# A change to a kernel

A Trainium2 kernel in raw Bass. Each change is traced through the code before it is run; then its result is given, and at the end why.

## The inputs

From the reference program:

~~~python
D_MODEL = 1024
BATCH = 1
SEQ = 256
DEPTH = 1
MLSTM_HEADS = 4
MLSTM_HEAD_DIM = D_MODEL // 8
MLSTM_WIDTH = MLSTM_HEADS * MLSTM_HEAD_DIM
HGRN_HEADS = 4
HGRN_HEAD_DIM = D_MODEL // 8
HGRN_WIDTH = HGRN_HEADS * HGRN_HEAD_DIM
MIX_WIDTH = MLSTM_WIDTH + HGRN_WIDTH
CONV_WIDTH = 4
MLSTM_CHUNK = 64
HGRN_CHUNK = 16
D_FF = ((8 * D_MODEL // 3 + 255) // 256) * 256
FFN_RESIDUAL_WEIGHT = 0.5
EPS = 1e-6
N_MOD = 9
M_NEG = -1e30
PROJ_SPLITS = [MLSTM_WIDTH, MLSTM_WIDTH, MLSTM_WIDTH, MLSTM_WIDTH, 2 * MLSTM_HEADS,
               HGRN_WIDTH, HGRN_WIDTH, HGRN_WIDTH, HGRN_WIDTH]
PROJ_WIDTH = sum(PROJ_SPLITS)
PROJ_IDX = list(np.cumsum(PROJ_SPLITS)[:-1])
CHUNK = 64
Q_BLOCK = 128
FOX_HEADS = 8
FOX_HEAD_DIM = 64
FOX_WIDTH = FOX_HEADS * FOX_HEAD_DIM
RWKV_HEADS = 8
RWKV_HEAD_DIM = 64
RWKV_WIDTH = RWKV_HEADS * RWKV_HEAD_DIM
W_LORA = 64
A_LORA = 64
G_LORA = 128
GN_EPS = 64e-5
PEER_HEADS = 8
PEER_N_KEYS = 128
PEER_N_EXPERTS = PEER_N_KEYS * PEER_N_KEYS
def setup_inputs(seed=0):
    out = dict(first_inputs(seed))
    for name, value in second_inputs(seed + 1).items():
        if name != "x":
            out[name + "_2"] = value
    return out
def setup_inputs(seed=0):
    import zlib
    import numpy as np
    out = dict(_drawn_inputs(seed))
    spreads = {}
    factors = {'ffn1_pre_g': 3.673,
     'ffn1_post_g': 4.79,
     'mix_post_g': 2.893,
     'mlstm_conv_b': 8.0,
     'mlstm_norm_g': 3.788,
     'hgrn_norm_g': 3.726,
     'ffn2_pre_g': 4.123,
     'ffn2_post_g': 5.045,
     'fox_f_bias_2': 35.128,
     'rwkv_w2_2': 8.0,
     'rwkv_k_k_2': 44.794,
     'rwkv_k_a_2': 4.348,
     'rwkv_ln_g_2': 5.377,
     'rwkv_ln_b_2': 45.225,
     'ln1_b_2': 3.945,
     'ln2_b_2': 5.685}
    for name, (base, spread) in spreads.items():
        noise = np.random.default_rng([zlib.crc32(name.encode()), seed]).standard_normal(out[name].shape)
        drawn = base * np.exp(spread * noise) if base else spread * noise
        out[name] = __import__('jax').numpy.asarray(drawn.astype(out[name].dtype))
    for name, factor in factors.items():
        out[name] = (out[name] * factor).astype(out[name].dtype)
    return out
~~~

## The kernel

This version passes the check below. Parts that the changes do not touch are left out, as marked.

~~~python
from contextlib import ExitStack
import concourse.bass as bass
import numpy as np
from concourse import mybir
ALU = mybir.AluOpType
ACT = mybir.ActivationFunctionType
F32 = mybir.dt.float32
F32R = mybir.dt.float32r
FP16 = mybir.dt.float16
U32 = mybir.dt.uint32
AX_X = mybir.AxisListType.X
P = 128
S, D, F = 256, 1024, 2816
TT, KT, FT = S // P, D // P, F // P
N_MOD = 9
# ... lines 16 to 77 left out
    at, where = 0, {}
# ... lines 79 to 82 left out
class Count:
    def __init__(self):
        self.n, self.term = 0, None
    def at(self, n):
        return n if self.term is None else self.term + n
class Banks:
    def __init__(self, banks, done, free):
        self.banks, self.done, self.free = banks, done, free
        self.filled, self.emptied = Count(), Count()
    def take(self, pe):
# ... lines 93 to 95 left out
        return self.banks[(c.n - 1) % 4]
# ... lines 97 to 102 left out
    def get(self, eng):
        c = self.emptied
        eng.wait_ge(self.done, c.at(c.n + 1))
        c.n += 1
        return self.banks[(c.n - 1) % 4]
    def through(self, eng):
        c = self.emptied
        eng.wait_ge(self.free, c.at(c.n + 4))
def loop(eng, total, unroll, body, counts):
    passes = total // unroll
    if passes > 1:
        starts = [c.n for c, _ in counts]
# ... lines 115 to 126 left out
def program(nc, dram, out, where):
    ctx = ExitStack()
    with ctx:
        sems = {}
        stream = dram["stream"]
        def sem(name):
            if name not in sems:
                sems[name] = ctx.enter_context(nc.semaphore(name))
            return sems[name]
        def sb(name, shape, dt=F32):
            return ctx.enter_context(nc.sbuf_tensor(name, shape, dt))
        sizes = {"arena3": FT * S, "arena4": 6 * D, "arena5": 7 * D, "arena1": N_MOD * D, "arena2": 6 * D}
        shared = {"ring": SLOTS * CHUNK, "yT": KT * S, "yb": TT * D, "field": sum(sizes.values()), "tiny": 512}
# ... lines 140 to 142 left out
        ring_flat_r, yT_r, yb_r, arena1_r, arena2_r, arena3_r, arena4_r, arena5_r, tiny_r = [
            rounded[name] for name in ("ring", "yT", "yb", "arena1", "arena2", "arena3", "arena4", "arena5", "tiny")]
        ring_flat, yT_flat, yb, field, tiny = [sb(name, [P, n]) for name, n in shared.items()]
# ... lines 146 to 149 left out
        yb = yb[:, :].rearrange("p (t d) -> p t d", t=TT)
# ... lines 151 to 154 left out
        n_const = max(b for _, b in where["const"].values())
# ... lines 156 to 159 left out
        n_cols = max(b for _, b in where["cols"].values())
# ... lines 161 to 164 left out
        xh = sb("xh", [P, TT, D])
        small = sb("small", [P, 512])
        banks = [ctx.enter_context(nc.psum_tensor(f"bank{i}", [P, 512], F32)) for i in range(8)]
        A = Banks(banks[:4], sem("act_bank_filled"), sem("act_bank_free"))
        V = Banks(banks[4:], sem("dve_bank_filled"), sem("dve_bank_free"))
        mod = arena1[:, :].rearrange("p (m d) -> p m d", m=N_MOD)
# ... lines 171 to 175 left out
        def halves(*places):
            return [arena[:, at:at + HALF] for arena, at in places]
        top_slots = {
            "ffn": [halves((arena4_r, 2048), (arena4_r, 3072)), halves((arena4_r, 4096), (arena4_r, 5120)),
                    halves((arena2_r, 0), (arena2_r, 1024))],
            "mix": [halves((arena5_r, 0), (arena5_r, 1024)), halves((arena5_r, 2048), (arena5_r, 3072)),
                    None, halves((arena2_r, 0), (arena2_r, 1024))],
            "mix2": [halves((arena2_r, 3072), (arena2_r, 4096)), halves((arena2_r, 5120), (arena4_r, 5120))],
# ... lines 184 to 187 left out
            "peer": [halves((arena3_r, 0), (arena3_r, 1024)), halves((arena3_r, 2048), (arena3_r, 3072))]}
        own_at = {"mix": ((arena2, arena2_r, 3072), halves((arena2_r, 5120), (arena5_r, 5632))),
                  "ffn2": ((arena5, arena5_r, 0), top_slots["ffn"][0]),
                  "mix2": ((arena2, arena2_r, 2048), halves((arena2_r, 4096), (arena4_r, 1024))),
                  "peer": ((arena5, arena5_r, 4096), top_slots["peer"][0])}
        def own_chunk(tag):
            (place, place_r, at), tops = own_at[tag]
            return place[:, at:at + CHUNK], place_r[:, at:at + CHUNK], tops
        def top_slot(stage, i):
            if stage in ("w_out", "w_o"):
                return top_slots[stage][i]
            special = {("mix", 15): 3, ("ffn", FT + FT // 2 - 1): 2}
            return top_slots[stage][special.get((stage, i), i % 2)]
        hT_top = arena5_r[:, 0:FT * S].rearrange("p (f s) -> p f s", s=S)
        act_junk = arena4[:, 0:D]
# ... lines 203 to 212 left out
        def v(ins):
            v_steps.n += 1
            ins.then_inc(sem("dve_step"), 1)
            nc.vector.wait_ge(sem("dve_step"), v_steps.at(v_steps.n))
        def a(ins):
            a_steps.n += 1
            ins.then_inc(sem("act_step"), 1)
            nc.scalar.wait_ge(sem("act_step"), a_steps.at(a_steps.n))
        def next_chunk(pe):
            g = chunks.n
            n = 16 * (g // SLOTS + 1)
            pe.wait_ge(landed[g % SLOTS], n if chunks.term is None else chunks.term * (16 // SLOTS) + n)
# ... lines 225 to 237 left out
        def top_chunk_act(act, gap=0):
            g = top_chunks.n
            n = 16 * (g // SLOTS + 1)
            act.wait_ge(landed[g % SLOTS], n if top_chunks.term is None else top_chunks.term * (16 // SLOTS) + n)
# ... lines 242 to 246 left out
        def rest_chunk_dve(dve, parts=range(2)):
# ... lines 248 to 252 left out
            for i in parts:
                top = slot_of("dve")[i]
                half = slice(i * HALF, (i + 1) * HALF)
                done = 2 * c.n - 1 + i
                dve.wait_ge(sem("weight_top_ready"), done if c.term is None else c.term * 2 + done)
# ... lines 258 to 270 left out
        def own_top_act(act, tag):
            whole, _, tops = own_chunk(tag)
            act.wait_ge(sem(f"own_landed_{tag}"), 16)
            for i, top in enumerate(tops):
                nc.scalar.copy(top, whole[:, i * HALF:(i + 1) * HALF]).then_inc(sem(f"own_top_{tag}"), 1)
        def own_rest_pool(pool, tag):
            whole, rest, tops = own_chunk(tag)
            for i, top in enumerate(tops):
                half = slice(i * HALF, (i + 1) * HALF)
                pool.wait_ge(sem(f"own_top_{tag}"), i + 1)
                nc.gpsimd.tensor_tensor(rest[:, half], whole[:, half], top.bitcast(F32), ALU.subtract
                                        ).then_inc(sem(f"own_split_{tag}"), 1)
        def split_dve(top, rest, x):
            v(nc.vector.tensor_copy(top, x))
            return nc.vector.tensor_tensor(rest, x, top.bitcast(F32), ALU.subtract)
        def three_passes(pe, bank, stays, moves, start, stop):
            (s_top, s_rest), (m_top, m_rest) = stays, moves
            first = pe.matmul(bank, s_top, m_top, start=start, stop=False)
            pe.matmul(bank, s_top, m_rest, start=False, stop=False)
            return first, pe.matmul(bank, s_rest, m_top, start=False, stop=stop)
        def root_act(n):
            roots["act"] += 1
            nc.scalar.wait_ge(root_asked, roots["act"])
            nc.scalar.activation(small[:, 64:64 + n], small[:, 0:n], ACT.Sqrt).then_inc(root_done, 1)
        def rstd_dve(dst, ss, n, scale, eps, meanwhile=None):
            roots["dve"] += 1
            nc.vector.tensor_scalar(small[:, 0:n], ss, scale, eps, ALU.mult, ALU.add).then_inc(root_asked, 1)
            if meanwhile is not None:
                meanwhile()
            nc.vector.wait_ge(root_done, roots["dve"])
            v(nc.vector.reciprocal(dst, small[:, 64:64 + n]))
        eps_col, ln_eps_col = small[:, 496:497], small[:, 497:498]
        bank_roots, norm_roots, halves_added = ({"dve": 0, "act": 0} for _ in range(3))
        BY_TOKEN, BY_HALF = [[1, 2], [3, 4]], [[1, 3], [2, 4]]
        def root_table_act():
            nc.scalar.activation(small[:, 502:503], eps_col, ACT.Sqrt)
        def bank_root_act(act, end, t, need):
            for n in range(2):
                act.wait_ge(V.done, end - 4 + need[t][n])
                ins = nc.scalar.activation(act_junk[:, n * 512:(n + 1) * 512], V.banks[(end - 4 + 2 * t + n) % 4][:, :], ACT.Square,
                                           accum_out=small[:, 384 + 2 * t + n:385 + 2 * t + n])
            a(ins)
            a(nc.scalar.activation(small[:, 380 + t:381 + t], small[:, 384 + 2 * t:385 + 2 * t], ACT.Identity, bias=eps_col, scale=1.0 / D))
            nc.scalar.activation(small[:, 388 + t:389 + t], small[:, 385 + 2 * t:386 + 2 * t], ACT.Sqrt, bias=small[:, 380 + t:381 + t],
                                 scale=1.0 / D).then_inc(sem("bank_root"), 1)
        def norm_root_act(act, t, ready, value):
            act.wait_ge(ready, value)
            a(nc.scalar.activation(act_junk, xh[:, t, :], ACT.Square, accum_out=small[:, 394 + t:395 + t]))
            nc.scalar.activation(small[:, 396 + t:397 + t], small[:, 394 + t:395 + t], ACT.Sqrt, bias=eps_col,
                                 scale=1.0 / D).then_inc(sem("norm_root"), 1)
        def inverse_root_dve(t):
            norm_roots["dve"] += 1
            nc.vector.wait_ge(sem("norm_root"), norm_roots["dve"])
            v(nc.vector.reciprocal(small[:, 398 + t:399 + t], small[:, 396 + t:397 + t]))
            return small[:, 398 + t:399 + t]
        def scaled_dve(t, sc):
            rstd = inverse_root_dve(t)
            v(nc.vector.scalar_tensor_tensor(yb[:, t, :], xh[:, t, :], rstd, mod[:, sc, :], ALU.mult, ALU.mult))
        def ahead_dve(dve, t, sc, tag):
            dve.wait_ge(sem(f"sum_{tag}"), t + 1)
            nc.vector.tensor_tensor(yb[:, t, :], xh[:, t, :], mod[:, sc, :], ALU.mult)
        def normed_dve(t, sh, tag):
            rstd = inverse_root_dve(t)
            for n in range(2):
# ... lines 335 to 354 stand in the diff
                halves_added["act"] += 1
                act.wait_ge(sem("half_added"), halves_added["act"])
                total = small[:, 400 + 2 * t:402 + 2 * t]
                a(nc.scalar.activation(act_junk[:, 0:512], xh[:, t, n * 512:(n + 1) * 512], ACT.Identity,
                                       accum_out=total[:, n:n + 1]))
                if n == 0:
                    a(nc.scalar.activation(small[:, 404 + t:405 + t], total[:, 0:1], ACT.Identity, scale=-1.0 / D))
                else:
                    less = small[:, 406 + t:407 + t]
                    means["act"] += 1
                    nc.scalar.activation(less, total[:, 1:2], ACT.Identity, bias=small[:, 404 + t:405 + t], scale=-1.0 / D
                                         ).then_inc(sem("mean_known"), 1)
                    act.wait_ge(sem("mean_known"), means["act"])
                    a(nc.scalar.activation(act_junk, xh[:, t, :], ACT.Square, bias=less,
                                           accum_out=small[:, 394 + t:395 + t]))
                    nc.scalar.activation(small[:, 396 + t:397 + t], small[:, 394 + t:395 + t], ACT.Sqrt,
                                         bias=ln_eps_col, scale=1.0 / D).then_inc(sem("norm_root"), 1)
        def layer_sum_dve(dve, t, n, first, need):
            at = slice(n * 512, (n + 1) * 512)
            dve.wait_ge(V.done, first + need[t][n])
            nc.vector.scalar_tensor_tensor(xh[:, t, at], xh[:, t, at], ALPHA, V.banks[(first + 2 * t + n) % 4][:, :],
                                           ALU.mult, ALU.add).then_inc(sem("half_added"), 1)
            halves_added["dve"] += 1
            V.emptied.n += 1
        def centred_dve(dve, t, gain):
            means["dve"] += 1
            dve.wait_ge(sem("mean_known"), means["dve"])
            nc.vector.scalar_tensor_tensor(yb[:, t, :], xh[:, t, :], small[:, 406 + t:407 + t], gain, ALU.add, ALU.mult)
        def layer_out_dve(t, shift, tag):
            rstd = inverse_root_dve(t)
            for n in range(2):
                at = slice(n * 512, (n + 1) * 512)
                nc.vector.scalar_tensor_tensor(xh[:, t, at], yb[:, t, at], rstd, shift[:, at], ALU.mult, ALU.add
                                               ).then_inc(sem(f"y_{tag}"), 1)
        def layer_banks_free_dve(dve):
# ... lines 390 to 415 stand in the diff
            for t in range(TT):
                busy_pe(pe, A, WAITED[tag][t])
                for k in range(0, KT, 4):
                    pe.wait_ge(sem(ready or f"y_{tag}"), 2 * t + k // 4 + 1 if tag in IN_HALVES else t + 1)
                    bank = A.take(pe)
                    for j in range(4):
                        ins = pe.transpose(bank[:, j * P:(j + 1) * P], src[:, t, (k + j) * P:(k + j + 1) * P],
                                           ident)
                    ins.then_inc(A.done, 1)
            if WAITED[tag][2]:
                busy_pe(pe, V, WAITED[tag][2])
        def turn_split_act(act, tokens=range(TT)):
            for t in tokens:
                for k in range(0, KT, 4):
                    bank = A.get(act)
                    nc.scalar.copy(y_top[:, t, k:k + 4, :], bank[:, :].rearrange("p (j s) -> p j s", j=4)
                                   ).then_inc(sem("y_top_ready"), 1)
        turns = Count()
        def turn_split_dve(dve, first_bank, parts=range(2 * TT)):
            for i in parts:
                t, k = i // 2, i % 2 * 4
                turns.n += 1
                dve.wait_ge(sem("y_top_ready"), turns.n)
                bank = A.banks[(first_bank + i) % 4]
                nc.vector.tensor_tensor(y_rest[:, t, k:k + 4, :], bank[:, :].rearrange("p (j s) -> p j s", j=4),
                                        y_top[:, t, k:k + 4, :].bitcast(F32), ALU.subtract).then_inc(A.free, 1)
        def moving_pe(pe, queue, k_tiles=KT, src=None):
            src = yT if src is None else src
# ... lines 444 to 454 left out
        def staying_pe(pe, queue, src=None):
            src = yT if src is None else src
# ... lines 457 to 488 left out
        def own_split_pe(pe, queue, tag):
            turned = turned_at[tag] + 8
            _, rest, tops = own_chunk(tag)
# ... lines 492 to 496 left out
            for j in range(2):
                for k in range(KT):
                    if j == 0 and k == KT // 2:
                        pe.wait_ge(A.free, turned)
                    at = slice(j * P, (j + 1) * P)
                    _, last = three_passes(pe, bank[:, j * S:(j + 1) * S].rearrange("p (t s) -> p t s", t=TT),
# ... lines 503 to 505 left out
        def output_pe(pe, stage, tag):
            chunk_at[stage] = chunks.n
            split_stage("pe", stage)
            four = [V.take(pe) for _ in range(4)]
# ... lines 510 to 539 left out
        BEHIND = {"ffn1": (10, 11), "mix": (16, 17)}
# ... lines 541 to 556 left out
        def first_sum_pe(pe, bank, tile, queue=A):
            pe.matmul(bank[:, :], cst("ones"), partial(tile), start=True, stop=True).then_inc(queue.done, 1)
        def first_turn_pe(pe, bank, i):
            t, k = i % 2, i // 2 * 4
            pe.wait_ge(sem("y_ffn1"), i + 1)
            for j in range(4):
                ins = pe.transpose(bank[:, j * P:(j + 1) * P], yb[:, t, (k + j) * P:(k + j + 1) * P], ident)
# ... lines 564 to 615 left out
        def first_turn_act(act, i):
            t, k = i % 2, i // 2 * 4
            act.wait_ge(V.done, FIRST_TURNS[i] + 1)
            bank = V.banks[FIRST_TURNS[i] % 4]
            nc.scalar.copy(y_top[:, t, k:k + 4, :], bank[:, :].rearrange("p (j s) -> p j s", j=4)
                           ).then_inc(sem("y_top_ready"), 1)
        def ada_act(act):
# ... lines 623 to 627 left out
            for tile in FIRST_ROWS[:2]:
                ada_groups_act(act, tile)
                ada_sum_act(act, tile)
                mark(f"row{tile}", A.free, 4 + A.emptied.n)
# ... lines 632 to 639 left out
        def ada_dve(dve):
# ... lines 641 to 646 left out
            for n, tile in enumerate(FIRST_ROWS[:2]):
                at = slice(n * 512, (n + 1) * 512)
                await_mark(dve, f"row{tile}")
                ins = nc.vector.scalar_tensor_tensor(mod[:, SC1, at], mod[:, SC1, at], 1.0, gains[:, 0, at], ALU.add, ALU.mult)
# ... lines 651 to 653 left out
            for n in range(2):
                bank = V.get(dve)
                at = slice(n * 512, (n + 1) * 512)
                for t in range(TT):
                    ins = nc.vector.scalar_tensor_tensor(yb[:, t, at], bank[:, :], 1.0 / 32, yb[:, t, at], ALU.mult, ALU.add
                                                         ).then_inc(sem("y_ffn1"), 1)
                dve.wait_ge(sem("y_ffn1"), 2 * n + 2)
                nc.vector.memset(small[:, 510:511], 0.0).then_inc(V.free, 1)
# ... lines 662 to 680 left out
        def late_groups_act(act, where):
            A.through(act)
            ada_groups_act(act, BEHIND[where][1])
        def ada_behind_sums_act(act, where):
            for tile in BEHIND[where]:
                ada_sum_act(act, tile)
            mark(f"rows_behind_{where}", A.free, 4 + A.emptied.n)
        def ada_rest_dve(dve):
            await_mark(dve, "hosted_rows")
            dve.wait_ge(sem("gains_in"), 32)
            nc.vector.scalar_tensor_tensor(mod[:, SC2, :], mod[:, SC2, :], 1.0, gains[:, 2, :], ALU.add, ALU.mult)
            nc.vector.scalar_tensor_tensor(mod[:, G1, :], mod[:, G1, :], 0.5, gains[:, 1, :], ALU.mult, ALU.mult
                                           ).then_inc(sem("rows_scaled"), 1)
            dve.wait_ge(sem("rows_scaled"), 1)
        def late_gate_dve(dve, g, weight, gain, where):
            await_mark(dve, f"rows_behind_{where}")
            dve.wait_ge(sem("late_gains_in"), 16)
            v(nc.vector.scalar_tensor_tensor(mod[:, g, :], mod[:, g, :], weight, gains[:, gain, :], ALU.mult, ALU.mult))
# ... lines 699 to 730 left out
        def first_tile_pe(pe, queue):
# ... lines 732 to 735 left out
            for half in range(2):
# ... lines 737 to 742 left out
                for j in range(2):
                    at = slice(j * P, (j + 1) * P)
# ... lines 745 to 751 left out
        def ffn_pe(pe, tag):
# ... lines 753 to 755 left out
            else:
                split_stage_behind_own("pe", "ffn")
                turn_pe(pe, yb, tag)
                ada_groups_pe(pe, BEHIND["mix"][1])
# ... lines 760 to 772 left out
            if tag == "ffn2":
                ada_behind_sums_pe(pe, "mix")
            four = [V.take(pe), V.take(pe)]
            def down_part(w, g, t):
                tokens = slice(t * P, (t + 1) * P)
                for k in range(2):
                    f = 2 * g + k
                    pe.wait_ge(sem(f"hidden_{tag}"), f + 1)
                    for n in range(2):
                        outs = slice(n * 512, (n + 1) * 512)
# ... lines 783 to 820 left out
        def ffn_act(act, tag):
            if tag == "ffn2":
                turn_split_act(act, (1,))
                late_groups_act(act, "mix")
            filled = Count()
            filled.n = V_seen[tag]
            def gate(g, j):
# ... lines 828 to 833 left out
                nc.scalar.activation(sgate[:, (filled.n - 1) % 4, :], V.banks[(filled.n - 1) % 4][:, 0:S],
                                     ACT.Silu).then_inc(sem("gate_ready"), 1)
            if tag == "ffn1":
# ... lines 837 to 845 left out
                for i in range(FT + 1, FT + FT // 2 - 1):
                    top_of_tile_act(act, i)
                    if i - 2 >= FT and i - 2 in SUM_BEHIND:
                        row_sum_act(act, SUM_BEHIND[i - 2])
                        mark("hosted_rows", A.free, 4 + A.emptied.n)
                act.wait_ge(sem("rows_scaled"), 1)
                top_chunk_act(act, 2)
                own_top_act(act, "mix")
                root_table_act()
                bank_root_act(act, V_end[tag], 0, BY_TOKEN)
                norm_root_act(act, 0, sem("sum_mix"), 1)
                bank_root_act(act, V_end[tag], 1, BY_TOKEN)
# ... lines 858 to 861 left out
                tops_behind_own_act("mix", "mix")
            else:
                loop(act, FT, 4, gate, [(filled, 4), (top_chunks, 4), (weight_splits["act"], 4)])
                ada_behind_sums_act(act, "mix")
                for _ in range(FT // 2 - 2):
                    top_chunk_act(act)
                top_chunk_act(act, 2)
                own_top_act(act, "mix2")
                root_table_act()
                bank_root_act(act, V_end[tag], 0, BY_TOKEN)
                bank_root_act(act, V_end[tag], 1, BY_TOKEN)
                tops_behind_own_act("mix2", "mix2")
        mix2_rows = 2 * ADA + FT + FT // 2 + 6 + 10 + 4 + FT + FT // 2
        gates = Count()
        def ffn_dve(dve, tag, sc, sh, g):
            if tag == "ffn2":
                rests_behind_own_dve("ffn", tag)
                turn_split_dve(dve, turned_at[tag], (1, 2, 3))
            def hidden_tile(i, j):
# ... lines 881 to 889 left out
                nc.vector.tensor_tensor(hT[:, i, :], sgate[:, (V.emptied.n - 1) % 4, :], bank[:, S:2 * S], ALU.mult
                                        ).then_inc(V.free, 1)
                V.through(dve)
# ... lines 893 to 898 left out
            else:
                loop(dve, FT, 4, hidden_tile,
                     [(V.emptied, 4), (gates, 4), (rest_chunks, 4), (weight_splits["dve"], 4), (v_steps, 4)])
# ... lines 902 to 909 left out
            if tag == "ffn1":
                residual_dve(dve, 0, g, BY_TOKEN, "mix")
                ahead_dve(dve, 0, SC2, "mix")
                normed_dve(0, SH2, "mix")
                residual_dve(dve, 1, g, BY_TOKEN, "mix")
                ahead_dve(dve, 1, SC2, "mix")
                turn_split_dve(dve, turned_at["mix"], (0,))
                normed_dve(1, SH2, "mix")
                rests_behind_own_dve("mix", "mix")
            else:
                late_gate_dve(dve, G3, 0.5, 5, "mix")
                residual_halves_dve(dve, 0, g, BY_TOKEN, "mix2")
                residual_halves_dve(dve, 1, g, BY_TOKEN, "mix2")
                rests_behind_own_dve("mix2", "mix2")
# ... lines 924 to 949 left out
        head_squares, head_root, head_rstd = [small[:, at:at + 16] for at in (128, 144, 160)]
        level_masks = cst("keep").rearrange("p (l s) -> p l s", s=P)
        gate8 = small[:, 256:272].rearrange("p (t g) -> p t g", t=TT)
        t_ax, t_e, t_l, t_lf, t_b, t_x, t_nm, t_m, t_den, t_em, t_rec = [
            small[:, 272 + 8 * i:280 + 8 * i].rearrange("p (t h) -> p t h", t=TT) for i in range(11)]
# ... lines 955 to 963 left out
        def narrow_pe(pe, n):
            bank = V.take(pe)
            for t in range(TT):
                both = bank[:, 2 * t * n:2 * (t + 1) * n].rearrange("p (x n) -> p x n", x=2)
                for k in range(KT):
                    at = slice(k * n, (k + 1) * n)
# ... lines 970 to 989 left out
        def mix_pe(pe):
            ada_groups_pe(pe, BEHIND["ffn1"][0])
            split_stage_behind_own("pe", "mix")
            turn_pe(pe, yb, "mix")
            ada_groups_pe(pe, BEHIND["ffn1"][1])
            chunk_at["mix"] = chunks.n
            own_split_pe(pe, A, "mix")
# ... lines 997 to 1000 left out
            for _ in range(5):
# ... lines 1002 to 1028 left out
            def decays(i):
                h, t = divmod(i, TT)
                at = slice(h * P, (h + 1) * P)
# ... lines 1032 to 1110 left out
            turn_pe(pe, yb, "mixed")
            output_pe(pe, "w_out", "mixed")
            V_end["mix"] = V.filled.n
            ada_groups_pe(pe, BEHIND["mix"][0])
        def mix_act(act):
# ... lines 1116 to 1119 left out
            for c in range(4):
# ... lines 1121 to 1123 left out
                mark(f"conv_in{c}", A.free, 4 + A.emptied.n)
# ... lines 1125 to 1139 left out
            mark("forget", A.free, 4 + A.emptied.n)
            act.wait_ge(sem("lb_diff"), 1)
            nc.scalar.activation(lb, lb, ACT.Sigmoid).then_inc(sem("lb_ready"), 1)
            for _ in range(4):
# ... lines 1144 to 1163 left out
            mark("mix_gates", A.free, 4 + A.emptied.n)
# ... lines 1165 to 1182 left out
            def decay_exp(i):
# ... lines 1184 to 1187 left out
                mark(f"decay{i}", A.free, 4 + A.emptied.n)
            def head_square(i):
                act.wait_ge(V.done, read_at[i])
                return nc.scalar.activation(square_junk[:, 8 + i, :], V.banks[(read_at[i] - 1) % 4][:, 0:P], ACT.Square,
                                            accum_out=head_squares[:, 8 + i:9 + i])
# ... lines 1193 to 1196 left out
            for i in range(last + 1):
# ... lines 1198 to 1202 left out
                if i == 1:
                    act.wait_ge(V.free, 4 + values_end["m"])
                    for t in range(TT):
                        for h in range(HEADS):
                            ins = nc.scalar.activation(square_junk[:, t * HEADS + h, :], dm[:, h, t * P:(t + 1) * P], ACT.Square,
                                                       accum_out=head_squares[:, t * HEADS + h:t * HEADS + h + 1])
# ... lines 1209 to 1223 left out
                if i - 1 in LOOPED:
                    ada_sum_act(act, LOOPED[i - 1])
                    mark("looped_rows", A.free, 4 + A.emptied.n)
# ... lines 1227 to 1237 left out
            own_top_act(act, "ffn2")
            bank_root_act(act, V_end["mix"], 0, BY_HALF)
            norm_root_act(act, 0, sem("sum_ffn2"), 1)
            bank_root_act(act, V_end["mix"], 1, BY_HALF)
# ... lines 1242 to 1244 left out
            tops_behind_own_act("ffn", "ffn2")
        def mix_pool(pool):
            pool.wait_ge(sem("masks_in"), 16)
            pool.wait_ge(begun, chunk_at["mix"] + 2)
# ... lines 1249 to 1255 left out
            for t in range(TT):
                y, gain = [x[:, t, 0:W1].rearrange("p (h w) -> p h w", w=P) for x in (yb, mixg)]
# ... lines 1258 to 1264 left out
            for t in range(TT):
                y = yb[:, t, W1:W1 + heads * P].rearrange("p (h w) -> p h w", w=P)
                rstd = head_rstd[:, 8:8 + TT * heads].rearrange("p (h t) -> p t h", t=TT)[:, t, :]
                nc.gpsimd.tensor_tensor(y, y, rstd.unsqueeze(2).broadcast_to([P, heads, P]), ALU.mult).then_inc(sem("h_scaled"), 1)
        def mix_dve(dve):
            vec = nc.vector
            turn_split_dve(dve, turned_at["mix"], (1, 2, 3))
            vec.memset(conv_in[:, :, 0:PAD], 0.0).then_inc(sem("conv_pad"), 1)
            narrow_split_dve(col("w_mif"), "mix")
# ... lines 1274 to 1276 left out
            V.through(dve)
# ... lines 1278 to 1298 left out
            for _ in range(2):
# ... lines 1300 to 1302 left out
            V.through(dve)
# ... lines 1304 to 1327 left out
            V.through(dve)
# ... lines 1329 to 1331 left out
            for _ in range(2):
                rest_chunk_dve(dve)
            for what, h in M_SEQ:
# ... lines 1335 to 1352 left out
                if what == "N":
# ... lines 1354 to 1357 left out
                    v(vec.reciprocal(t_rec[:, :, h], t_rec[:, :, h]))
# ... lines 1359 to 1363 left out
            def decay(i):
# ... lines 1365 to 1367 left out
                at = slice(t * P, (t + 1) * P)
# ... lines 1369 to 1375 left out
            def mask(i):
# ... lines 1377 to 1379 left out
                V.through(dve)
# ... lines 1381 to 1384 left out
            def take_out(i):
                h, t = divmod(i, TT)
                at = slice(W1 + h * P, W1 + (h + 1) * P)
                if i == 0:
                    dve.wait_ge(sem("gains_mixed"), 2)
                if i < last - 1:
                    dve.wait_ge(sem("h_squared"), i + 1)
                    bank = V.get(dve)
                    vec.tensor_tensor(yb[:, t, at], bank[:, 0:P], mixg[:, t, at], ALU.mult).then_inc(V.free, 1)
# ... lines 1394 to 1396 left out
                v(vec.reciprocal(rstd, head_root[:, 8 + i:9 + i]))
                bank = V.get(dve)
                vec.scalar_tensor_tensor(yb[:, t, at], bank[:, 0:P], rstd, mixg[:, t, at], ALU.mult, ALU.mult
# ... lines 1400 to 1403 left out
            for i in range(last + 1):
# ... lines 1405 to 1410 left out
                if i == 3:
                    dve.wait_ge(sem("m_roots"), 1)
                    vec.reciprocal(head_rstd[:, 0:8], head_root[:, 0:8]).then_inc(sem("m_rstd"), 1)
                if i == last:
                    V.through(dve)
                    dve.wait_ge(sem("h_roots"), 1)
                    vec.reciprocal(head_rstd[:, 8:8 + last - 1], head_root[:, 8:8 + last - 1]).then_inc(sem("h_rstd"), 1)
# ... lines 1418 to 1422 left out
            for _ in range(3):
# ... lines 1424 to 1426 left out
            v(nc.vector.scalar_tensor_tensor(mod[:, SC3, :], mod[:, SC3, :], 1.0, gains[:, 4, :], ALU.add, ALU.mult))
            residual_dve(dve, 0, G2, BY_HALF, "ffn2")
            ahead_dve(dve, 0, SC3, "ffn2")
            normed_dve(0, SH3, "ffn2")
            residual_dve(dve, 1, G2, BY_HALF, "ffn2")
            ahead_dve(dve, 1, SC3, "ffn2")
            turn_split_dve(dve, turned_at["ffn2"], (0,))
            normed_dve(1, SH3, "ffn2")
# ... lines 1435 to 1469 left out
        PAR = [slice(0, DH), slice(DH, P)]
# ... lines 1471 to 1493 left out
        def fox_exp_act(act, s):
            for h in (s, s + 1):
                act.wait_ge(sem("fox_max"), h + 1)
                for t, a0, b0 in ((0, 0, P), (1, P, 3 * P)):
                    ins = nc.scalar.activation(fdm[:, h, a0:b0], fdm[:, h, a0:b0], ACT.Exp,
                                               bias=f_nm[:, t, h:h + 1], accum_out=f_den[:, t, h:h + 1])
# ... lines 1500 to 1504 left out
        def fox_max_dve(dve, s):
            vec = nc.vector
            for h in (s, s + 1):
# ... lines 1508 to 1510 left out
                V.through(dve)
# ... lines 1512 to 1514 left out
        def fox_probs_dve(dve, s):
            vec = nc.vector
            for h in (s, s + 1):
                dve.wait_ge(sem("fox_exp"), h + 1)
                v(vec.reciprocal(f_rec[:, :, h], f_den[:, :, h]))
# ... lines 1520 to 1540 left out
        def tile_ap(x, m, par):
            n, j = divmod(m, PAIRS // SUB)
            return x[par, SUB * j:SUB * (j + 1), n * CH:(n + 1) * CH] if x is rh else x[par, n, j * DH:(j + 1) * DH]
# ... lines 1544 to 1557 left out
        def group_centre_dve(dve, g):
# ... lines 1559 to 1562 left out
            V.through(dve)
            vec.tensor_tensor(of_group(tmp, g), x, x, ALU.mult).then_inc(sem("group_squares"), 1)
        def group_variance_dve(dve, g):
            bank = V.get(dve)
            nc.vector.tensor_scalar(of_group(tmp, g), wide_bank(bank), 1.0 / DH, GN_EPS, ALU.mult, ALU.add).then_inc(V.free, 1)
            V.through(dve)
            dve.sem_inc(sem("group_variance"), 1)
        def group_scale_dve(dve, g):
            vec, x, root = nc.vector, of_group(yr, g), of_group(tmp, g)
            dve.wait_ge(sem("group_root"), g + 1)
            v(vec.reciprocal(root, root))
# ... lines 1574 to 1627 left out
        def square_pe(pe, g, step, left, right):
            bank = take_as(pe, A, f"square{g}_{step}")
# ... lines 1630 to 1634 left out
        def inverse_pe(pe, g, step):
            wait_emptied(pe, f"square{g}_{step - 1}")
            wait_emptied(pe, f"u{g}" if step == 1 else f"inverse{g}_{step - 1}")
# ... lines 1638 to 1640 left out
            bank = take_as(pe, V, f"inverse{g}_{step}")
# ... lines 1642 to 1664 left out
        def state_pe(pe, n):
# ... lines 1666 to 1669 left out
            for j in range(PAIRS // SUB):
                m, at = c * (PAIRS // SUB) + j, slice(j * P, (j + 1) * P)
# ... lines 1672 to 1754 left out
        def erased_act(act, g):
# ... lines 1756 to 1758 left out
            mark(f"erased{g}", A.free, 4 + A.emptied.n)
        def written_act(act, g):
# ... lines 1761 to 1763 left out
            mark(f"written{g}", A.free, 4 + A.emptied.n)
# ... lines 1765 to 1768 left out
        def read_act(act, n):
            bank = A.get(act)
            nc.scalar.copy(yr[:, :, n * CH:(n + 1) * CH], bank[:, 0:P].rearrange("p (q s) -> p q s", q=PAIRS)).then_inc(A.free, 1)
            mark(f"y_chunks{n // (GRP // SUB)}", A.free, 4 + A.emptied.n)
        def solve_act(act, g):
# ... lines 1774 to 1776 left out
            mark(f"solve{g}", A.free, 4 + A.emptied.n)
# ... lines 1778 to 1807 left out
        def scores_dve(dve, g):
# ... lines 1809 to 1813 left out
            V.through(dve)
# ... lines 1815 to 1818 left out
        def inverse_dve(dve, g, step):
            bank = V.get(dve)
            nc.vector.tensor_tensor(inverse[step % 2], inverse[(step - 1) % 2], quad(bank[:, 0:256]), ALU.add).then_inc(V.free, 1)
            V.through(dve)
# ... lines 1823 to 1876 left out
        def mix2_pe(pe):
            chunk_at["mix2"] = chunks.n
            split_stage_behind_own("pe", "mix2")
            turn_pe(pe, xh, "mix2", "sum_mix2")
            own_split_pe(pe, A, "mix2")
            pe.wait_ge(sem("narrow_mix2"), 1)
            narrow_pe(pe, FOX_H)
            lora_parts = ((PAR[0], wa, 0), (PAR[1], wa, 0), (slice(0, P), gl, 512))
# ... lines 1885 to 1939 left out
            chunk_two = [next_chunk(pe)[:, :].rearrange("p (k n) -> p k n", k=4) for _ in range(2)]
# ... lines 1941 to 1955 left out
            turn_pe(pe, yb, "merged")
            output_pe(pe, "w_o", "merged")
            V_end["mix2"] = V.filled.n
        def mix2_act(act):
# ... lines 1960 to 1962 left out
            for c in range(11):
                bank = A.get(act)
                if c < 7:
                    at = (2 * c - 2) % 14
                    nc.scalar.copy(raw[:, at:at + 2, 1:], two(bank)).then_inc(A.free, 1)
                    mark(f"raw{c}", A.free, 4 + A.emptied.n)
# ... lines 1969 to 1979 left out
                if c in (3, 4):
# ... lines 1981 to 1987 left out
                    mark("decay_and_a", A.free, 4 + A.emptied.n)
# ... lines 1989 to 1992 left out
                if c == 7:
# ... lines 1994 to 1996 left out
                    mark("norms", A.free, 4 + A.emptied.n)
# ... lines 1998 to 2025 left out
            for n in range(2):
                for t in range(TT):
                    at = gates2[:, t, n * D:(n + 1) * D]
                    act.wait_ge(A.free, 4 + A.emptied.n)
# ... lines 2030 to 2037 left out
            for _ in range(3):
                top_chunk_act(act, 4)
            act.dma_start(arena2[:, 0:2 * D], dram["lns"][0:2 * D].partition_broadcast(P)).then_inc(sem("lns_in"), 16)
            own_top_act(act, "peer")
            layer_norm_act(act, [(t, n) for n in range(2) for t in range(TT)])
            tops_behind_own_act("peer", "peer")
        lns = arena2[:, 0:2 * D].rearrange("p (m d) -> p m d", m=2)
        def mix2_dve(dve):
            vec = nc.vector
            turn_split_dve(dve, turned_at["mix2"])
            vec.memset(raw[:, :, 0:1], 0.0)
            narrow_split_dve(col("w_fox"), "mix2")
# ... lines 2050 to 2061 left out
            V.through(dve)
# ... lines 2063 to 2075 left out
            V.through(dve)
# ... lines 2077 to 2096 left out
            V.through(dve)
# ... lines 2098 to 2101 left out
            def inverse_norm(i):
                v(vec.tensor_scalar(half(tmp, i), half(tmp, i), 1e-12, None, ALU.max))
                v(vec.reciprocal(half(tmp, i), half(tmp, i)))
# ... lines 2105 to 2154 left out
            def fox_part(i):
# ... lines 2156 to 2159 left out
                at = slice(n * 512, (n + 1) * 512)
                vec.tensor_tensor(yb[:, t, at], gates2[:, t, at], bank[:, :], ALU.mult).then_inc(V.free, 1)
# ... lines 2162 to 2165 left out
            def merge_dve(n, t):
                bank = V.get(dve)
                at = slice(n * 512, (n + 1) * 512)
                vec.tensor_tensor(part[:, n, :], gates2[:, t, n * 512 + D:(n + 1) * 512 + D], bank[:, :],
                                  ALU.mult).then_inc(V.free, 1)
                V.through(dve)
                return vec.tensor_tensor(yb[:, t, at], yb[:, t, at], part[:, n, :], ALU.add)
# ... lines 2173 to 2188 left out
            turn_split_dve(dve, turned_at["merged"])
            for _ in range(3):
                rest_chunk_dve(dve)
            first = V_end["mix2"] - 4
# ... lines 2193 to 2195 left out
            for t in range(TT):
                layer_sum_dve(dve, t, 1, first, BY_HALF)
                centred_dve(dve, t, lns[:, 0, :])
                layer_out_dve(t, lns[:, 1, :], "peer")
            layer_banks_free_dve(dve)
            rests_behind_own_dve("peer", "peer")
# ... lines 2202 to 2265 left out
        def peer_pe(pe):
            chunk_at["peer"] = chunks.n
            split_stage_behind_own("pe", "peer")
            turn_pe(pe, xh, "peer")
            own_split_pe(pe, A, "peer")
            for _ in range(7):
# ... lines 2272 to 2286 left out
            for t in range(TT):
                for k in range(0, KT, 4):
                    bank = A.take(pe)
                    for j in range(4):
                        ins = pe.transpose(bank[:, j * P:(j + 1) * P], xh[:, t, (k + j) * P:(k + j + 1) * P], ident)
# ... lines 2292 to 2347 left out
            four = [V.take(pe) for _ in range(4)]
            def v_tile(g, j):
# ... lines 2350 to 2355 left out
                for t in range(TT):
                    tokens = slice(t * P, (t + 1) * P)
                    for n in range(2):
                        outs = slice(n * 512, (n + 1) * 512)
# ... lines 2360 to 2388 left out
        def peer_act(act):
# ... lines 2390 to 2397 left out
            def top_expert():
# ... lines 2399 to 2403 left out
                act.wait_ge(expert_landed[n % E_SLOTS], full if tops.term is None else tops.term * (16 // E_SLOTS) + full)
# ... lines 2405 to 2497 left out
        def peer_dve(dve):
# ... lines 2499 to 2506 left out
            vec.memset(small[:, 506:507], 0.0).then_inc(sem("best_ready"), 1)
# ... lines 2508 to 2578 left out
            vec.memset(small[:, 507:508], 0.0).then_inc(sem("all_scaled"), 1)
# ... lines 2580 to 2626 left out
        source += tile_at(LOOPED.values()) + list(range(rest_at + 16, rest_at + 20)) + tile_at(BEHIND["mix"])
# ... lines 2628 to 2636 left out
        def _(sp):
# ... lines 2638 to 2642 left out
            for g in range(SLOTS, len(source)):
# ... lines 2644 to 2647 left out
                if g in row_behind:
# ... lines 2649 to 2651 left out
                    for place, half in zip(row_places[h % 2], (slice(0, HALF), slice(HALF, CHUNK))):
                        sp.dma_start(place, stream[tile_at(HOSTED)[h]][:, half]).then_inc(row_landed[h % 2], 16)
# ... lines 2654 to 2668 left out
            for i in range(2 * TT):
                t, at = i // 2, slice(i % 2 * 512, (i % 2 + 1) * 512)
                sp.wait_ge(sem("y_result"), i + 1)
                sp.dma_start(out.rearrange("b (t p) d -> p (b t) d", p=P)[:, t, at], xh[:, t, at]).then_inc(sem("out_written"), 16)
            sp.wait_ge(sem("out_written"), 16 * 2 * TT)
        @block.tensor
        def _(pe):
# ... lines 2676 to 2682 left out
        def _(act):
            act.dma_start(xh[:, :, :], dram["x"].rearrange("b (t p) d -> p (b t) d", p=P)).then_inc(sem("x_in"), 16)
            act.dma_start(arena2[:, 0:D], dram["gains"][0:D].partition_broadcast(P)).then_inc(sem("first_gain_in"), 16)
            nc.scalar.memzero(small[:, 500:501]).then_inc(A.free, 4)
# ... lines 2687 to 2693 left out
        def _(pool):
# ... lines 2695 to 2704 left out
        def _(dve):
            nc.vector.memset(small[:, 501:502], 0.0).then_inc(V.free, 4)
# ... lines 2707 to 2768 left out
~~~

## The check

Each version is built for the chip and then run in the instruction-level simulator with its race detector on. The run must end, and the outputs must be finite and agree with the reference within bounds. A version can fail by a data race, a semaphore race, a deadlock, NaN or inf, wrong values, a read of memory that it has not written, or a refusal by the build. The simulator fills memory that was never written with NaN and refuses most reads of bytes that still belong to an earlier tile.

## Change 1, to the kernel above

~~~diff
--- before.py
+++ after.py
@@ -335,20 +335,26 @@
                 at = slice(n * 512, (n + 1) * 512)
                 nc.vector.scalar_tensor_tensor(yb[:, t, at], yb[:, t, at], rstd, mod[:, sh, at], ALU.mult, ALU.add
                                                ).then_inc(sem(f"y_{tag}"), 1)
-        def residual_dve(dve, t, g, need, tag):
-            bank_roots["dve"] += 1
-            dve.wait_ge(sem("bank_root"), bank_roots["dve"])
-            v(nc.vector.reciprocal(small[:, 392 + t:393 + t], small[:, 388 + t:389 + t]))
+        def gated_banks_dve(dve, t, g, need):
             first = V.emptied.n - 2 * t
             for n in range(2):
                 at = slice(n * 512, (n + 1) * 512)
                 dve.wait_ge(V.done, first + need[t][n])
                 V.emptied.n += 1
-                nc.vector.scalar_tensor_tensor(yb[:, t, at], V.banks[(first + 2 * t + n) % 4][:, :],
-                                               small[:, 392 + t:393 + t], mod[:, g, at], ALU.mult, ALU.mult
-                                               ).then_inc(V.free, 1)
+                ins = nc.vector.tensor_tensor(yb[:, t, at], V.banks[(first + 2 * t + n) % 4][:, :], mod[:, g, at], ALU.mult)
+            v(ins)
+            bank_roots["dve"] += 1
+            dve.wait_ge(sem("bank_root"), bank_roots["dve"])
+            v(nc.vector.reciprocal(small[:, 392 + t:393 + t], small[:, 388 + t:389 + t]))
+        def gated_half_dve(t, n):
+            at = slice(n * 512, (n + 1) * 512)
+            return nc.vector.scalar_tensor_tensor(xh[:, t, at], yb[:, t, at], small[:, 392 + t:393 + t], xh[:, t, at],
+                                                  ALU.mult, ALU.add)
+        def residual_dve(dve, t, g, need, tag):
+            gated_banks_dve(dve, t, g, need)
+            gated_half_dve(t, 0).then_inc(V.free, 2)
+            gated_half_dve(t, 1).then_inc(sem(f"sum_{tag}"), 1)
             V.through(dve)
-            nc.vector.tensor_tensor(xh[:, t, :], xh[:, t, :], yb[:, t, :], ALU.add).then_inc(sem(f"sum_{tag}"), 1)
         means = {"dve": 0, "act": 0}
         def layer_norm_act(act, order):
             for t, n in order:
@@ -390,26 +396,17 @@
             dve.wait_ge(sem("half_added"), halves_added["dve"])
             nc.vector.memset(small[:, 511:512], 0.0).then_inc(V.free, 4)
         def residual_halves_dve(dve, t, g, need, tag):
-            bank_roots["dve"] += 1
-            dve.wait_ge(sem("bank_root"), bank_roots["dve"])
-            v(nc.vector.reciprocal(small[:, 392 + t:393 + t], small[:, 388 + t:389 + t]))
-            first = V.emptied.n - 2 * t
+            gated_banks_dve(dve, t, g, need)
             for n in range(2):
-                at = slice(n * 512, (n + 1) * 512)
-                dve.wait_ge(V.done, first + need[t][n])
-                V.emptied.n += 1
-                nc.vector.scalar_tensor_tensor(yb[:, t, at], V.banks[(first + 2 * t + n) % 4][:, :],
-                                               small[:, 392 + t:393 + t], mod[:, g, at], ALU.mult, ALU.mult
-                                               ).then_inc(V.free, 1)
-                V.through(dve)
-                nc.vector.tensor_tensor(xh[:, t, at], xh[:, t, at], yb[:, t, at], ALU.add).then_inc(sem(f"sum_{tag}"), 1)
+                gated_half_dve(t, n).then_inc(sem(f"sum_{tag}"), 1)
+            nc.vector.memset(small[:, 509:510], 0.0).then_inc(V.free, 2)
         def busy_pe(pe, queue, n):
             c = queue.filled
             pe.wait_ge(queue.free, c.at(c.n + 1))
             for _ in range(n):
                 pe.matmul(queue.banks[c.n % 4][:, 0:P], ident, ident, start=True, stop=True)
         IN_HALVES = ("mix", "ffn2", "mix2", "peer")
-        WAITED = {"mix": (0, 16, 0), "ffn2": (0, 14, 0), "mix2": (0, 6, 5), "merged": (0, 0, 3), "peer": (0, 13, 4),
+        WAITED = {"mix": (0, 11, 0), "ffn2": (0, 8, 0), "mix2": (0, 4, 5), "merged": (0, 0, 3), "peer": (0, 13, 4),
                   "mixed": (0, 0, 0)}
         def turn_pe(pe, src, tag, ready=None):
             turned_at[tag] = A.filled.n
~~~

### Trace

1. The diff, hunk by hunk.
 - `gated_banks_dve` is new. It multiplies two V banks by `mod[:, g, at]` into `yb`, then waits for `bank_root` and takes the reciprocal into `small[:, 392+t]`.
 - `gated_half_dve` is new: `xh = yb * rstd + xh` on one half.
 - `residual_dve` now frees two banks with one increment of 2 on half 0, signals `sum_{tag}` on half 1, and then runs `V.through`.
 - `residual_halves_dve` signals `sum_{tag}` per half, and a memset of `small[:, 509:510]` raises `V.free` by 2.
 - `WAITED` falls from 16, 14, 6 to 11, 8, 4 for mix, ffn2 and mix2.

2. Arithmetic. The old value was `(bank * rstd) * mod`, added to `xh`. The new one is `(bank * mod) * rstd + xh`. The operand order of `scalar_tensor_tensor` is in0 `yb`, scalar `small[:, 392+t]`, in1 `xh`, with ops mult and add. The values agree up to rounding. `ACT.Sqrt` of the bank squares still uses the ungated bank, so the norm is unchanged.

3. Operand rules. The new `tensor_tensor` has one PSUM input and one SBUF input, with output in SBUF; the skill's PSUM page allows one PSUM tensor input for VectorE. The second instruction has two SBUF inputs over all 128 partitions, both starting in quadrant 0, so the quadrant hazard does not arise. Its in-place `xh` keeps identical input and output patterns.

4. Bank indices by hand, with N as `V.emptied.n` on entry.
 - t=0: first = N. n=0 waits done N+1 and reads bank N%4. n=1 waits N+2 under `BY_TOKEN` (N+3 under `BY_HALF`) and reads bank (N+1)%4. `emptied` becomes N+2.
 - t=1: first = N+2-2 = N. The banks are (N+2)%4 and (N+3)%4, waits N+3, N+4 (`BY_HALF`: N+2, N+4). `emptied` becomes N+4.
 These are the old waits and banks. `first` is computed before the loop moves `emptied`, so it is not disturbed.

5. `V.free` values. It starts at 4, so before t=0 it holds N+4. In `residual_dve`, half 0 brings it to N+6, and `V.through` waits `c.n + 4` = N+6, which is met. t=1 gives N+8. In the halves form the memset gives N+6, then N+8. No count is short. Could PE take a bank too early? The increment of 2 follows both bank reads, whose completion `v(ins)` waits for, and follows the `bank_root` wait, which covers ACT's Squares. So neither reader of a freed bank is still running.

6. Is `yb` half 0 complete when it is read? The n=0 product carries no increment; `v(ins)` sits on n=1. VectorE's queue is strict FIFO, and the wait on the later instruction puts the earlier one behind it. `bank_root_act` relies on the same form, with `a(ins)` only on its second Square. The reciprocal is also inside `v(...)`, so the scalar operand is not stale.

7. `yb` is now overwritten before the `bank_root` wait. Could a reader of the old `yb` still be active? For ffn1 and ffn2, PE's transposes of `yb` precede the down matmuls in PE order, and matmuls complete in order; `V.done` at first+1 follows them. For mix, `turn_pe(pe, yb, "mixed")` comes before `output_pe`, so the same wait orders it. GpSimd's writes of `yb` must feed those transposes. No old reader is left unordered by the printed lines.

8. Readiness of `mod[:, g, :]`. G1 is scaled in `ada_rest_dve`, followed by `dve.wait_ge(sem("rows_scaled"), 1)`. G3 comes from `late_gate_dve`, closed by `v`, just before the residuals. G2's scaling is in omitted lines; it was a DVE operand before, and the lost `bank_root` wait before it comes from ACT work on banks, which does not name `mod`.

9. Readers of `xh`. `norm_root_act` waits `sum_mix` ≥ 1, now raised once per token by half 1; half 0 precedes it on the same FIFO. `ahead_dve` waits `sum` ≥ t+1 before overwriting `yb[:, t, :]`, and half 1's reading of `yb` is finished then. For mix2, `turn_pe` waits `2*t + k//4 + 1`, so values 1 to 4, matched by four increments. Each half's tiles of `xh` are finished by its own increment. The write of `xh` still follows `bank_root`.

10. The lost wait before the bank reads. ACT runs Square on `V.banks[(end - 4 + 2*t + n) % 4]` after done `end - 4 + need[t][n]`. DVE now reads the same bank after the same `V.done` value, with nothing between the two. For t=0, n=0 both can start together. The data cannot be corrupted in the memory-order sense, since both only read. On silicon the PSUM page counts this as a collision, reads against reads included, with wrong data and status 1004. Previously `dve.wait_ge(sem("bank_root"), ...)` kept them apart, as `h_squared` does in `take_out`. Whether the simulator's detector reports a read-read pair on one bank is not shown; a race over contents needs a write. This stays the one open danger.

11. PE against these bank reads: under `BY_TOKEN` and `BY_HALF` the awaited bank's accumulation is done, and PE's other writes go to other banks until `V.free` rises. No write meets either reader.

12. The memset of column 509: printed users of high `small` columns are 496, 497, 500 to 502, 506, 507, 510 and 511. The second memset comes after `v` waits on later DVE instructions. Omitted lines could name 509, but none printed does. The `V.through` removed from the halves form guarded the `yb` read, now covered by `v(ins)`.

13. `WAITED` changes only how many junk matmuls `busy_pe` issues. Its `pe.wait_ge(queue.free, c.at(c.n + 1))` stays, and each real `take` follows in PE order. The product overwrites nothing live, as the bank is already free. Fewer fillers cannot block.

14. Weighing. Counts, values, operands and write orders all close. The riskiest new access is DVE's bank read beside ACT's Square; no line serialises it, but both are reads, and the bank's reuse is closed by the `bank_root` wait before `then_inc(V.free, 2)`. The forecast is a pass, with a bank conflict report as the main alternative.

Verdict before the run: it passes the check (chance of passing: 70 in 100).

### Result

The version failed with a data race.

~~~text
PsumBankConflict: PSUM bank conflict (core 0): Activation READ(bank4) and the earlier DVE READ(bank4) both use PSUM bank 4, partitions 0-31, and nothing orders them: the earlier instruction is DVE instruction #211 and engine Activation is only synchronized with DVE instructions through #210.
Prior Instruction I-13554 : DVE TensorTensor wait:S[dve_bank_filled]>=29 out=[dt.float32@yb_set:[[2048, 128], [1, 512]]] in=[dt.float32@bank4_set:[[512, 128], [1, 512]], dt.float32@field_set+20992:[[34304, 128], [1, 512]]] op=AluOpType.mult 
Current Instruction I-11091 : ACT Activation wait:S[dve_bank_filled]>=29 out=[dt.float32@field_set+5632:[[34304, 128], [1, 512]], dt.float32@small_set+384:[[512, 128], [1, 1]]] in=[dt.float32@bank4_set:[[512, 128], [1, 512]], 0, 1, 0] func=ActivationFunctionType.Square 
~~~

## Trying a fix

Step 10 found it: with N = 28, `first + need[0][0]` and `end - 4 + need[0][0]` are both 29, so DVE #211's product with G1 and ACT's Square into `small` column 384 both read bank4 unordered. Each product must wait for its bank's Square.

~~~diff
--- before.py
+++ after.py
@@ -305,10 +305,12 @@
         def root_table_act():
             nc.scalar.activation(small[:, 502:503], eps_col, ACT.Sqrt)
+        bank_squares = {"dve": 0, "act": 0}
         def bank_root_act(act, end, t, need):
             for n in range(2):
                 act.wait_ge(V.done, end - 4 + need[t][n])
-                ins = nc.scalar.activation(act_junk[:, n * 512:(n + 1) * 512], V.banks[(end - 4 + 2 * t + n) % 4][:, :], ACT.Square,
-                                           accum_out=small[:, 384 + 2 * t + n:385 + 2 * t + n])
-            a(ins)
+                nc.scalar.activation(act_junk[:, n * 512:(n + 1) * 512], V.banks[(end - 4 + 2 * t + n) % 4][:, :], ACT.Square,
+                                     accum_out=small[:, 384 + 2 * t + n:385 + 2 * t + n]).then_inc(sem("bank_squared"), 1)
+                bank_squares["act"] += 1
+            act.wait_ge(sem("bank_squared"), bank_squares["act"])
             a(nc.scalar.activation(small[:, 380 + t:381 + t], small[:, 384 + 2 * t:385 + 2 * t], ACT.Identity, bias=eps_col, scale=1.0 / D))
             nc.scalar.activation(small[:, 388 + t:389 + t], small[:, 385 + 2 * t:386 + 2 * t], ACT.Sqrt, bias=small[:, 380 + t:381 + t],
@@ -342,4 +344,6 @@
                 dve.wait_ge(V.done, first + need[t][n])
                 V.emptied.n += 1
+                bank_squares["dve"] += 1
+                dve.wait_ge(sem("bank_squared"), bank_squares["dve"])
                 ins = nc.vector.tensor_tensor(yb[:, t, at], V.banks[(first + 2 * t + n) % 4][:, :], mod[:, g, at], ALU.mult)
             v(ins)
~~~

Both engines take t = 0 then t = 1, n = 0 then 1, in all three stages, so each DVE count names the Square of its own bank, and the product still runs before the `bank_root` wait. ACT's wait for both Squares replaces `a(ins)` and covers both accumulator columns. No Square waits for the product of its own bank or for a later one, so no deadlock arises. The risks are one more semaphore and a hidden hazard on `yb` in left-out lines. Chance of passing: 85 in 100.

The patched version failed with a data race.

~~~text
RaceCondition: Single-core race (core 0)
WRITE(yb) without proper synchronization with prior op READ(yb_rounded) which is PE instruction #2338, but this WRITE is only synchronized with PE instructions through #2324.
Prior Instruction I-3142 :  PE Matmult out=[dt.float32@bank7_set:[[512, 128], [1, 512]]] in=[dt.float32r@ring_rounded_set+4096:[[8192, 128], [1, 512]], dt.float32r@yb_rounded_set:[[2048, 128], [1, 128]]] start_tensor_calc=False stop_tensor_calc=False tile_size=(128, 128) tile_position=(0, 0) 
Current Instruction I-13994 : DVE TensorTensor wait:S[bank_squared]>=5 out=[dt.float32@yb_set:[[2048, 128], [1, 512]]] in=[dt.float32@bank6_set:[[512, 128], [1, 512]], dt.float32@field_set+24064:[[34304, 128], [1, 512]]] op=AluOpType.mult 
~~~

### A second try, on top of the first

The bank conflict is gone; the race now shown was hidden behind it, and step 7 missed it. `bank_squared` at 5 and bank6 mean the mix stage, t = 0, n = 0. Under `BY_HALF` that product waits only for `first` + 1, so DVE knows PE through #2324. PE #2338, which fills bank7, the bank of t = 0, n = 1, still reads yb_rounded at offset 0 as an operand; likely a part of the turned activations shares `yb`. The earlier code wrote `yb` after `bank_root`, whose Squares had waited for `first` + 3. Change 1 moved the product ahead of that wait, and the first try restored only the n = 0 Square. A repair can hold both products of a token until its last bank is done: `need[t][1]`, under `BY_HALF` 3 for t = 0 and 4 for t = 1.

~~~diff
--- before.py
+++ after.py
@@ -342,5 +342,5 @@
             for n in range(2):
                 at = slice(n * 512, (n + 1) * 512)
-                dve.wait_ge(V.done, first + need[t][n])
+                dve.wait_ge(V.done, first + need[t][1])
                 V.emptied.n += 1
                 bank_squares["dve"] += 1
~~~

Both products of token t now follow PE's last matmul for that token, the same PE point that the old `bank_root` wait gave before `yb` was written, and they still precede the root. `need[t][1]` is at least `need[t][0]`, so each bank is complete, and PE reaches that count without a new release of V. What remains is another hidden reader or a semaphore count in left-out lines; the restored ordering makes a pass likely. Chance of passing: 87 in 100.

The patched version passed the check.

The run confirms that both faults are gone; the patched version was not run on a chip. The patch cures them and keeps the products ahead of the `bank_root` wait. It gives up the overlap of the n = 0 product with PE's work for n = 1; under `BY_TOKEN` no run showed that order to be needed. That `yb` holds turned activations was a guess at left-out lines.

## Why change 1 failed

Two rules decide the case. The message's bank conflict check, like the Trainium skill's PSUM page, forbids two engines on one bank × quadrant together, reads against reads included. The race check forbids a write over bytes that another engine may still read. Before the change, the `bank_root` wait gave both orders: it followed the Sqrt, which follows `a(ins)` on the Squares of both banks, and those Squares had waited for both of the token's counts of `V.done`.

A count for one bank proves that PE has finished its matmuls up to the one that raised the count, and so that this bank is complete. It says nothing of an operand that later matmuls, into another bank, still read.

Results on a chip could be wrong: for overlapping streams of accesses, that page measures ScalarE read with VectorE read colliding on 20 of 20 executes, with mostly wrong data for the colliding readers and status 1004. This kernel on a chip: not run.

The trace in hindsight. Step 10 found the exact pair, "For t=0, n=0 both can start together", and named the lost `bank_root` wait. It then let the finding go with "since both only read" and "Whether the simulator's detector reports a read-read pair on one bank is not shown". The step had itself cited the page's "reads against reads included", which was reason to forecast a failure. Its phrase "The data cannot be corrupted in the memory-order sense" covers only the order of accesses; the forecast set aside the wrong data that the same step expects on silicon.

Step 14 set the risk aside because both accesses are reads and the `bank_root` wait stands before `then_inc(V.free, 2)`. That wait orders the reuse of the bank by PE, not DVE's read against ACT's. Its claim that "write orders all close" is false, and so is step 10's "the one open danger": the earlier write of `yb` was a second one. Step 11 covered only PE's use of the banks.

Step 7 asked the right question about the earlier write of `yb` but counted only the transposes as PE's readers, so its "No old reader is left unordered" does not hold. The output matmuls of the mix stage read the same bytes as an operand. The printed name `yb_r`, listed among the `rounded` views, was a reason to look for such a reader; the lines that use it are left out. The index and count work of steps 4 and 5 stands.

To carry over. When a change moves a PSUM read and an SBUF write ahead of a wait on another engine's result, list all that the wait kept apart. Equal waits on the producer order neither reader against the other, and two engines' unordered reads of one bank × quadrant conflict too; a count for one finished bank does not free an operand that matmuls into the next bank still read.
